# Rescheduling the early gate projections, the first small-weight split, and the placement of the compressed-weight copy and output remainder within a step

A Trainium2 kernel in raw Bass, reviewed for correctness before it was run.

## The reference

~~~python
import numpy as np
import jax
import jax.numpy as jnp
from jax import lax
D_MODEL = 1024
BATCH = 1
SEQ = 512
DEPTH = 2
EPS = 1e-6
ROPE_THETA = 10000.0
NEG = -1e30
TINY = 1e-30
Q_BLOCK = 128
NSA_HEADS = 8
NSA_KV_GROUPS = 2
NSA_HEAD_DIM = 64
CMP_BLOCK = 32
CMP_STRIDE = 16
CMP_HIDDEN = 4 * NSA_HEAD_DIM
SLC_BLOCK = 64
SLC_TOPK = 16
N_LOCAL_FORCED = 2
FORCE_BONUS = 1e4
SLC_Q_BLOCK = 64
WINDOW = 512
MLA_HEADS = 8
MLA_Q_LORA = 256
MLA_KV_LORA = 128
MLA_NOPE = 64
MLA_ROPE = 32
MLA_V = 64
D_FF = 4 * D_MODEL
NSA_Q_COLS = NSA_HEADS * NSA_HEAD_DIM
NSA_KV_COLS = 2 * NSA_KV_GROUPS * NSA_HEAD_DIM
NSA_GATE_COLS = 3 * NSA_HEADS
IN_SPLITS = (NSA_Q_COLS, NSA_KV_COLS, NSA_KV_COLS, NSA_KV_COLS, NSA_GATE_COLS,
             MLA_Q_LORA, MLA_KV_LORA, MLA_ROPE, D_MODEL, D_MODEL)
IN_COLS = sum(IN_SPLITS)
kernel_name = 'hybrid_nsa_mla_gated_block'
def rms_norm(x, g):
    xf = x.astype(jnp.float32)
    y = xf * lax.rsqrt(jnp.mean(xf * xf, axis=-1, keepdims=True) + EPS)
    return (y * g.astype(jnp.float32)).astype(x.dtype)
def rope(x, pos):
    d = x.shape[-1]
    inv = ROPE_THETA ** (-jnp.arange(0, d, 2, dtype=jnp.float32) / d)
    ang = pos.astype(jnp.float32)[:, None] * inv[None, :]
    cos, sin = jnp.cos(ang), jnp.sin(ang)
    x1, x2 = jnp.split(x.astype(jnp.float32), 2, axis=-1)
    out = jnp.concatenate([x1 * cos - x2 * sin, x1 * sin + x2 * cos], axis=-1)
    return out.astype(x.dtype)
def masked_softmax(s, mask):
    sf = jnp.where(mask, s.astype(jnp.float32), NEG)
    m = jnp.max(sf, axis=-1, keepdims=True)
    e = jnp.where(mask, jnp.exp(sf - m), 0.0)
    p = e / jnp.maximum(jnp.sum(e, axis=-1, keepdims=True), TINY)
    return p.astype(s.dtype)
def split_cols(t):
    offsets = np.cumsum(np.array(IN_SPLITS))[:-1].tolist()
    return jnp.split(t, offsets, axis=-1)
def overlap_matrix(n_cmp, n_slc):
    start = np.arange(n_cmp) * CMP_STRIDE
    sel = np.arange(n_slc) * SLC_BLOCK
    lo = np.maximum(start[:, None], sel[None, :])
    hi = np.minimum(start[:, None] + CMP_BLOCK, sel[None, :] + SLC_BLOCK)
    return (np.clip(hi - lo, 0, None) / CMP_BLOCK).astype(np.float32)
_gather_bg = jax.vmap(jax.vmap(lambda t, i: t[i]))
def nsa_attention(q_flat, kv_cmp, kv_slc, kv_win, gate_logits, cmp_pe, cmp_w1, cmp_w2, pos):
    B, S, _ = q_flat.shape
    G, R, hd = NSA_KV_GROUPS, NSA_HEADS // NSA_KV_GROUPS, NSA_HEAD_DIM
    scale = hd ** -0.5
    q = rope(q_flat.reshape(B, S, G, R, hd).transpose(0, 2, 3, 1, 4), pos)
    def split_kv(kv):
        a = kv.reshape(B, S, 2, G, hd).transpose(2, 0, 3, 1, 4)
        return rope(a[0], pos), a[1]
    k_c, v_c = split_kv(kv_cmp)
    k_s, v_s = split_kv(kv_slc)
    k_w, v_w = split_kv(kv_win)
    n_cmp = (S - CMP_BLOCK) // CMP_STRIDE + 1
    blk_idx = jnp.arange(n_cmp)[:, None] * CMP_STRIDE + jnp.arange(CMP_BLOCK)[None, :]
    def compress(t, j):
        tb = t[:, :, blk_idx] + cmp_pe[j]
        h = jax.nn.silu(tb.reshape(B, G, n_cmp, CMP_BLOCK * hd) @ cmp_w1[j])
        return h @ cmp_w2[j]
    kc = compress(k_c, 0)
    vc = compress(v_c, 1)
    cmp_end = jnp.arange(n_cmp) * CMP_STRIDE + CMP_BLOCK - 1
    cmp_mask = cmp_end[None, :] <= pos[:, None]
    s_cmp = jnp.einsum('bgrsd,bgnd->bgrsn', q, kc) * scale
    p_cmp = masked_softmax(s_cmp, cmp_mask)
    o_cmp = jnp.einsum('bgrsn,bgnd->bgrsd', p_cmp, vc)
    n_slc = S // SLC_BLOCK
    k_top = min(SLC_TOPK, n_slc)
    ov = jnp.asarray(overlap_matrix(n_cmp, n_slc))
    imp = jnp.einsum('bgrsn,nj->bgsj', p_cmp.astype(jnp.float32), ov)
    blk = jnp.arange(n_slc)[None, :]
    cur = (pos // SLC_BLOCK)[:, None]
    causal = blk <= cur
    forced = (blk == 0) | ((cur - blk >= 0) & (cur - blk < N_LOCAL_FORCED))
    score = jnp.where(causal, imp + jnp.where(forced, FORCE_BONUS, 0.0), NEG)
    vals, sel_idx = lax.top_k(score, k_top)
    sel_ok = vals > 0.5 * NEG
    QS = SLC_Q_BLOCK
    nq = S // QS
    qc = jnp.moveaxis(q.reshape(B, G, R, nq, QS, hd), 3, 0)
    ic = jnp.moveaxis(sel_idx.reshape(B, G, nq, QS, k_top), 2, 0)
    okc = jnp.moveaxis(sel_ok.reshape(B, G, nq, QS, k_top), 2, 0)
    pc = pos.reshape(nq, QS)
    def slc_block(args):
        qb, ib, okb, tb = args
        tok = (ib[..., None] * SLC_BLOCK + jnp.arange(SLC_BLOCK)).reshape(
            ib.shape[:-1] + (ib.shape[-1] * SLC_BLOCK,))
        kg = _gather_bg(k_s, tok)
        vg = _gather_bg(v_s, tok)
        mask = jnp.repeat(okb, SLC_BLOCK, axis=-1) & (tok <= tb[:, None])
        s = jnp.einsum('bgrqd,bgqtd->bgrqt', qb, kg) * scale
        p = masked_softmax(s, mask[:, :, None])
        return jnp.einsum('bgrqt,bgqtd->bgrqd', p, vg)
    o_slc = lax.map(slc_block, (qc, ic, okc, pc))
    o_slc = jnp.moveaxis(o_slc, 0, 3).reshape(B, G, R, S, hd)
    nb = S // Q_BLOCK
    pad = ((0, 0), (0, 0), (WINDOW, 0), (0, 0))
    band = jnp.arange(nb)[:, None] * Q_BLOCK + jnp.arange(Q_BLOCK + WINDOW)[None, :]
    kband = jnp.moveaxis(jnp.pad(k_w, pad)[:, :, band], 2, 0)
    vband = jnp.moveaxis(jnp.pad(v_w, pad)[:, :, band], 2, 0)
    kpos = band - WINDOW
    qw = jnp.moveaxis(q.reshape(B, G, R, nb, Q_BLOCK, hd), 3, 0)
    pw = pos.reshape(nb, Q_BLOCK)
    def win_block(args):
        qb, kb, vb, tq, tk = args
        diff = tq[:, None] - tk[None, :]
        mask = (tk[None, :] >= 0) & (diff >= 0) & (diff < WINDOW)
        s = jnp.einsum('bgrqd,bgkd->bgrqk', qb, kb) * scale
        p = masked_softmax(s, mask)
        return jnp.einsum('bgrqk,bgkd->bgrqd', p, vb)
    o_win = lax.map(win_block, (qw, kband, vband, pw, kpos))
    o_win = jnp.moveaxis(o_win, 0, 3).reshape(B, G, R, S, hd)
    g = jax.nn.sigmoid(gate_logits).reshape(B, S, 3, G, R).transpose(2, 0, 3, 4, 1)[..., None]
    o = g[0] * o_cmp + g[1] * o_slc + g[2] * o_win
    return o.transpose(0, 3, 1, 2, 4).reshape(B, S, NSA_HEADS * hd)
def mla_attention(cq, ckv, k_rope_raw, q_norm, kv_norm, w_uq, w_ukv, pos):
    B, S, _ = cq.shape
    H = MLA_HEADS
    dq = MLA_NOPE + MLA_ROPE
    q = (rms_norm(cq, q_norm) @ w_uq).reshape(B, S, H, dq).transpose(0, 2, 1, 3)
    q = jnp.concatenate([q[..., :MLA_NOPE], rope(q[..., MLA_NOPE:], pos)], axis=-1)
    kv = (rms_norm(ckv, kv_norm) @ w_ukv).reshape(B, S, H, MLA_NOPE + MLA_V).transpose(0, 2, 1, 3)
    k_nope, v = kv[..., :MLA_NOPE], kv[..., MLA_NOPE:]
    k_pe = rope(k_rope_raw[:, None], pos)
    k = jnp.concatenate([k_nope, jnp.broadcast_to(k_pe, (B, H, S, MLA_ROPE))], axis=-1)
    scale = dq ** -0.5
    nb = S // Q_BLOCK
    qc = jnp.moveaxis(q.reshape(B, H, nb, Q_BLOCK, dq), 2, 0)
    pc = pos.reshape(nb, Q_BLOCK)
    def blk(args):
        qb, tq = args
        s = jnp.einsum('bhqd,bhkd->bhqk', qb, k) * scale
        p = masked_softmax(s, tq[:, None] >= pos[None, :])
        return jnp.einsum('bhqk,bhkd->bhqd', p, v)
    o = jnp.moveaxis(lax.map(blk, (qc, pc)), 0, 2).reshape(B, H, S, MLA_V)
    return o.transpose(0, 2, 1, 3).reshape(B, S, H * MLA_V)
def setup_inputs(seed: int = 0) -> dict:
    key = jax.random.key(seed)
    ks = jax.random.split(key, 20)
    L = DEPTH
    hd = NSA_HEAD_DIM
    def nrm(k, shape, scale):
        return jax.random.normal(k, shape, jnp.float32) * scale
    def gain(k, shape):
        return 1.0 + nrm(k, shape, 0.02)
    return {
        'x': nrm(ks[0], (BATCH, SEQ, D_MODEL), 1.0),
        'attn_norm': gain(ks[1], (L, D_MODEL)),
        'w_in': nrm(ks[2], (L, D_MODEL, IN_COLS), D_MODEL ** -0.5),
        'cmp_pe': nrm(ks[3], (L, 2, CMP_BLOCK, hd), 0.1),
        'cmp_w1': nrm(ks[4], (L, 2, CMP_BLOCK * hd, CMP_HIDDEN), (CMP_BLOCK * hd) ** -0.5),
        'cmp_w2': nrm(ks[5], (L, 2, CMP_HIDDEN, hd), CMP_HIDDEN ** -0.5),
        'nsa_w_o': nrm(ks[6], (L, NSA_Q_COLS, D_MODEL), NSA_Q_COLS ** -0.5),
        'mla_q_norm': gain(ks[7], (L, MLA_Q_LORA)),
        'mla_kv_norm': gain(ks[8], (L, MLA_KV_LORA)),
        'mla_w_uq': nrm(ks[9], (L, MLA_Q_LORA, MLA_HEADS * (MLA_NOPE + MLA_ROPE)), MLA_Q_LORA ** -0.5),
        'mla_w_ukv': nrm(ks[10], (L, MLA_KV_LORA, MLA_HEADS * (MLA_NOPE + MLA_V)), MLA_KV_LORA ** -0.5),
        'mla_w_o': nrm(ks[11], (L, MLA_HEADS * MLA_V, D_MODEL), (MLA_HEADS * MLA_V) ** -0.5),
        'w_out': nrm(ks[12], (L, D_MODEL, D_MODEL), D_MODEL ** -0.5),
        'mlp_norm': gain(ks[13], (L, D_MODEL)),
        'w_up': nrm(ks[14], (L, D_MODEL, D_FF), D_MODEL ** -0.5),
        'w_down': nrm(ks[15], (L, D_FF, D_MODEL), D_FF ** -0.5),
        'final_norm': gain(ks[16], (D_MODEL,)),
    }
def reference(x, attn_norm, w_in, cmp_pe, cmp_w1, cmp_w2, nsa_w_o, mla_q_norm, mla_kv_norm,
              mla_w_uq, mla_w_ukv, mla_w_o, w_out, mlp_norm, w_up, w_down, final_norm):
    S = x.shape[1]
    pos = jnp.arange(S, dtype=jnp.int32)
    for l in range(DEPTH):
        xn = rms_norm(x, attn_norm[l])
        (nsa_q, kv_c, kv_s, kv_w, nsa_g, cq, ckv, k_rope_raw,
         gate_a, gate_b) = split_cols(xn @ w_in[l])
        o_a = nsa_attention(nsa_q, kv_c, kv_s, kv_w, nsa_g, cmp_pe[l], cmp_w1[l], cmp_w2[l], pos)
        o_b = mla_attention(cq, ckv, k_rope_raw, mla_q_norm[l], mla_kv_norm[l],
                            mla_w_uq[l], mla_w_ukv[l], pos)
        merged = (jax.nn.sigmoid(gate_a) * (o_a @ nsa_w_o[l])
                  + jax.nn.sigmoid(gate_b) * (o_b @ mla_w_o[l]))
        x = x + merged @ w_out[l]
        hn = rms_norm(x, mlp_norm[l])
        x = x + jnp.square(jax.nn.relu(hn @ w_up[l])) @ w_down[l]
    return rms_norm(x, final_norm)
_drawn_inputs = setup_inputs
def setup_inputs(seed=0):
    import zlib
    import numpy as np
    out = dict(_drawn_inputs(seed))
    spreads = {}
    factors = {'attn_norm': 8.0,
     'cmp_pe': 2.711,
     'mla_q_norm': 8.0,
     'mla_kv_norm': 8.0,
     'final_norm': 2.846}
    for name, (base, spread) in spreads.items():
        noise = np.random.default_rng([zlib.crc32(name.encode()), seed]).standard_normal(out[name].shape)
        drawn = base * np.exp(spread * noise) if base else spread * noise
        out[name] = jnp.asarray(drawn.astype(out[name].dtype))
    for name, factor in factors.items():
        out[name] = (out[name] * factor).astype(out[name].dtype)
    return out
~~~

## The kernel before

This version passed the check below.

Parts that the change does not touch are left out, as marked.

~~~python
from contextlib import ExitStack
import concourse.bass as bass
from concourse import mybir
F32 = mybir.dt.float32
R32 = mybir.dt.float32r
BF16 = mybir.dt.bfloat16
ACT = mybir.ActivationFunctionType
ALU = mybir.AluOpType
AX = mybir.AxisListType
P = 128
L = 2
S = 512
D = 1024
KT = D // P
QT = S // P
HD = 64
HEADS = 8
PAIRS = HEADS // 2
N_CMP = (S - 32) // 16 + 1
NC = 32
EPS = 1e-6
TINY = 1e-30
NSA_SCALE = HD ** -0.5
MLA_SCALE = 96 ** -0.5
NGATE = 2 * KT
PREFIX = [("KC", 0), ("VC", 0), ("KS", 0), ("V", 0), ("KW", 0), ("V", 1), ("Q", 0), ("CQ", 0), ("Q", 1), ("CQ", 1),
          ("W1", 0), ("CQ", 2), ("W1", 1), ("Q", 2), ("W1", 2), ("MISC", 0), ("W1", 3), ("Q", 3), ("W1", 4), ("GATE", 0),
          ("GATE", 1), ("W1", 5), ("W2K", 0), ("GATE", 2), ("W1", 6), ("GATE", 3), ("W1", 7), ("GATE", 4), ("W2V", 0)]
FIRST_GATE, EARLY = 5, 12
DURING = [("GATE", i) for i in range(FIRST_GATE, EARLY)] + [("MLA", 0)] + [("GATE", i) for i in range(EARLY, NGATE)]
LATE = [("MLA", 1), ("MLA", 2), ("WA", 0), ("MLA", 3), ("WA", 1), ("WA", 2), ("WA", 3)]
UNITS = PREFIX + DURING + LATE
UNIT = {item: u for u, item in enumerate(UNITS)}
U_WB = len(UNITS)
U_OUT = U_WB + KT // 2
U_MLP = U_OUT + KT
QUARTERS = 4
U_QUARTER = 2 * KT
NU = U_MLP + QUARTERS * U_QUARTER
SMALL_UNITS = ("W1", "W2K", "W2V")
SMALL = [u for u, item in enumerate(UNITS) if item[0] in SMALL_UNITS]
BIG = [u for u in range(NU) if u not in SMALL]
SN = {u: n for n, u in enumerate(SMALL)}
BN = {u: b for b, u in enumerate(BIG)}
NS, NB = len(SMALL), len(BIG)
BN.update({NU + b: NB + b for b in range(2)})
SMALL_AT = {("Q", 1): [0], ("CQ", 1): [1], ("CQ", 2): [2], ("Q", 2): [3], ("MISC", 0): [4], ("Q", 3): [5],
            ("GATE", 1): [7], ("GATE", 2): [8], ("GATE", 3): [9]}
def earlier(u):
    if u in SN:
        return SMALL[SN[u] - 2] if SN[u] >= 2 else -1
    return BIG[BN[u] - 2] if BN[u] >= 2 else BN[u] - 2
WUSED0 = 2
NSA_JOBS = [(t, e, br, qt) for t in range(PAIRS) for e in range(2) for br in range(2) for qt in reversed(range(QT))]
MLA_JOBS = [(t, e, 0, qt) for t in range(PAIRS) for e in range(2) for qt in reversed(range(QT))]
JOBS = NSA_JOBS + MLA_JOBS
NJ, NSA_NJ = len(JOBS), len(NSA_JOBS)
NHP = NJ // QT
NHEAD = 2 * HEADS
PT_STEP = 384
PT_LEN = 3 * PT_STEP + S
LAG_SUM, LAG_T, LAG_SPLIT, LAG_PV, LAG_O = 2, 4, 5, 6, 7
STEPS = NJ + LAG_O + 2
LATE_AT = {STEPS - 5: [0, 2], STEPS - 4: [1, 3], STEPS - 3: [4, 5]}
LATE_ROW = {m: j + 1 for m, j in ((2, NJ - 5), (3, NJ - 4), (4, NJ - 3), (5, NJ - 1))}
PROB_ROWS = [0, 1, 2, 3, 6]
PIECES = 4
FILL = {i: [] for i in range(STEPS)}
FILL[10].append((("WT", 0), 0))
FILL[12].append((("WT", 1), 0))
for n in range(len(DURING) * PIECES):
    at = max(n - 1, 0) if n < PIECES else n - 1 + n // PIECES if n < 3 * PIECES else 14 + (n - 3 * PIECES) * 6 // 5
    FILL[at].append((DURING[n // PIECES], n % PIECES))
for item, steps in ((("MLA", 1), (65, 66, 67, 71)), (("MLA", 2), (73, 74, 75, 78)), (("WA", 0), (76, 77, 79, 80)),
                    (("MLA", 3), (81, 82, 83, 86)), (("WA", 1), (84, 85, 87, 88)), (("WA", 2), (90, 91, 93, 94)),
                    (("WA", 3), (96, 97, 98, 99))):
    for piece, i in enumerate(steps):
        FILL[i].append((item, piece))
FIRST_STEP = {item: min(i for i in FILL if (item, 0) in FILL[i]) for item in DURING + LATE}
LAST_STEP = {item: max(i for i in FILL if any(item == x for x, _ in FILL[i])) for item in DURING + LATE}
SPLIT_STEP = {}
for u in range(UNIT[DURING[0]] + 1, U_WB + 2):
    SPLIT_STEP[u] = max(FIRST_STEP[UNITS[u - 1]] if u <= U_WB else 0,
                        max([LAST_STEP.get(UNITS[v], -1) + 1 for v in BIG if v < min(u, U_WB) and (u - v) % 2 == 0], default=0))
def tile_of(item, piece):
    name, i = item
    if name == "MLA":
        return [("MQ", i, 0), ("MQ", i, 1), ("MK", i, 0), ("MV", i, 0)][piece]
    if name == "WA":
        return ("A", 2 * i + piece // 2)
    return item
def ends(item, piece):
    return not (item[0] == "GATE" and piece < PIECES - 1 or item[0] == "WA" and piece % 2 == 0)
FIRST_TILES = [("KC", 0), ("VC", 0), ("KS", 0), ("KW", 0), ("Q", 0), ("CQ", 0), ("Q", 1), ("CQ", 1), ("CQ", 2), ("Q", 2),
               ("CM", 0), ("MISC", 0), ("CB", 0), ("CB", 1), ("GT", 0), ("Q", 3), ("HT", 0), ("GATE", 0), ("GATE", 1),
               ("W2K", 0), ("GATE", 2), ("CS", 0), ("GATE", 3), ("CS", 1), ("GATE", 4), ("HT", 1), ("W2V", 0)]
ENDED = [(i, tile_of(*piece)) for i in range(STEPS) for piece in FILL[i] if ends(*piece)]
TILES = FIRST_TILES + [t for _, t in ENDED]
TILE = {t: g for g, t in enumerate(TILES)}
G_OUT = len(TILES)
G_MLP = G_OUT + KT
NG = G_MLP + QUARTERS * U_QUARTER
GFREE0 = KT + 4
EMPTY = {}
for i, t in ENDED:
    EMPTY[t] = max([i + 1] + list(EMPTY.values()))
EMPTY_AT = {i: [t for t in EMPTY if EMPTY[t] == i] for i in range(-2, STEPS + 1)}
BANK = {t: g % 4 for g, t in enumerate(FIRST_TILES)}
for t in (("HT", 1), ("W2V", 0), ("WT", 0), ("WT", 1)):
    BANK[t] = 5
shared = [t for _, t in ENDED if t[0] != "WT"]
for n, t in enumerate(shared):
    BANK[t] = (n + 1 + BANK["GATE", FIRST_GATE - 1]) % 2
LAST_BANKS = [0, 1, 4, 5]
BANKS = [BANK[t] for t in TILES] + [LAST_BANKS[n % 4] for n in range(NG - G_OUT)]
BEFORE = [max([h for h in range(g) if BANKS[h] == BANKS[g]],
              default=max([-len(LAST_BANKS)] + [h - NG for h in range(NG) if BANKS[h] == BANKS[g]])) for g in range(NG)]
LAST_T = [max(g for g, t in enumerate(FIRST_TILES) if BANK[t] == 2 + i) for i in range(2)]
ROPED = [("KC", 0), ("KS", 0), ("KW", 0), ("Q", 0), ("Q", 1), ("Q", 2), ("Q", 3)]
PR_ATTN, PR_MLP, PR_QN, PR_KVN, PR_PE, NPAR = 0, 8, 16, 18, 19, 51
QK_AFTER = [NSA_NJ // 2, NSA_NJ, NSA_NJ + 8, NSA_NJ + 16]
V_AFTER = [8, NSA_NJ // QT, NSA_NJ // QT + 2, NSA_NJ // QT + 4]
MHI, MLO = {}, {}
for i in range(STEPS):
    for t in EMPTY_AT[i] + EMPTY_AT[i - 1]:
        if (t[0] in ("MK", "MV")) == (t in EMPTY_AT[i]) and t[0] in ("MQ", "MK", "MV"):
            MHI[t] = len(MHI)
    for name, p in DURING + LATE:
        if name == "MLA" and p < 2:
            if FIRST_STEP[name, p] == i:
                MHI["PE", p] = len(MHI)
            if FIRST_STEP[name, p] == i - 1:
                MLO["PE", p] = len(MLO)
    for t in EMPTY_AT[i - 2]:
        if t[0] == "MQ":
            MLO[t] = len(MLO)
NMHI, NMLO = len(MHI), len(MLO)
AREA = 10240
# ... lines 139 to 149 left out
def build(nc, units, units_n, params, x_in, tables, cf32, cmasks, gates_dram, out):
    ctx = ExitStack()
    with ctx:
        def sb(name, shape, dt):
            return ctx.enter_context(nc.sbuf_tensor(name, shape, dt))
        def bank(name):
            return ctx.enter_context(nc.psum_tensor(name, [P, 512], F32))
        def sem(name):
            return ctx.enter_context(nc.semaphore(name))
# ... lines 159 to 164 left out
        with nc.sbuf_tensor("csq", [P, 3, S], F32) as csq:
            pass
        pcT = sb("pcT", [P, 2, 2, S], R32)
        with nc.sbuf_tensor("narrow", [P, 2, 2, 1024], R32) as narrow:
            with nc.sbuf_tensor("stage_n", [P, 2, 1024], F32) as stage_n:
                pass
        cn = sb("cn", [P, 2, 3, S], R32)
        on = sb("on", [P, 2, 3, S], R32)
        vblk = sb("vblk", [P, 2, 4, P], R32)
        F = sb("F", [P, 8, S], F32)
        E = sb("E", [P, 6, S], F32)
        Y = sb("Y", [P, 2, S], F32)
# ... lines 177 to 192 left out
        QS = area[:, 0:4096].rearrange("p (h n) -> p h n", h=HEADS)
        KN = area[:, 4096:8192].rearrange("p (g b c n) -> p b g c n", b=2, g=2, c=2)
        VN = area[:, 8192:10240].rearrange("p (t b g n) -> p t b g n", t=QT, b=2, g=2)
        MQ = area[:, 0:4096].rearrange("p (s e c n) -> p s e c n", s=2, e=2, c=2)
        MK = area[:, 4096:8192].rearrange("p (s e c n) -> p s e c n", s=2, e=2, c=2)
        MV = [pcT[:, 0, :, :].rearrange("p c n -> p (c n)").rearrange("p (t e n) -> p t e n", t=QT, e=2),
              area[:, 8192:9216].rearrange("p (t e n) -> p t e n", t=QT, e=2)]
        H = area[:, 0:8192].rearrange("p (c m n) -> p c m n", c=2, m=KT)
        PT = area_b[:, :].rearrange("p (s c n) -> p s c n", s=2, c=2)
        TB = area_b[:, 0:4096].rearrange("p (k j c n) -> p k j c n", k=2, j=16, c=2)
        HK = area_b[:, 4096:4352].rearrange("p (c j n) -> p c j n", c=2, j=2)
        kcmp = area_b[:, S + PT_STEP:S + PT_STEP + 4 * NC].rearrange("p (c n) -> p c n", c=2)
        HV = area_b[:, 4352:5376].rearrange("p (c j g n) -> p c j g n", c=2, j=2, g=2)
# ... lines 206 to 210 left out
        G = [bank("G0"), bank("G1")]
        SB = [bank("S0"), bank("S1")]
        TP = [bank("T0"), bank("T1")]
        O = [bank("O0"), bank("O1")]
        PS = G + TP + O
# ... lines 216 to 253 left out
        def tp_view(i, qt):
            return TP[i][:, 0:(qt + 1) * P].rearrange("p (k n) -> p k n", n=P)
        def closes(j):
            t, e, br, qt = JOBS[j]
            if qt > 0 or (j < NSA_NJ and br == 0):
                return None
            return (0 if j < NSA_NJ else HEADS) + 2 * t + e
        def o_place(n, c):
# ... lines 262 to 348 left out
        def _(pool):
# ... lines 350 to 356 left out
            with pool.Fori(0, L) as l:
# ... lines 358 to 387 left out
                def mla_key_rest(p, scaled):
                    pool.wait_ge(s_scl, l * NJ + scaled)
                    u = max(v for v in SPLIT_STEP if SPLIT_STEP[v] <= FIRST_STEP["MLA", p])
                    split_done(pool, l, u)
                    pool.wait_ge(s_mhi, l * NMHI + (MHI["PE", p] + 1))
# ... lines 393 to 422 left out
                for i in range(STEPS):
                    for u in SPLIT_STEP:
                        if SPLIT_STEP[u] == i - 1:
                            split_lo(u)
                    if i % 2 == 0 and 0 <= i - LAG_SUM < NJ:
                        scale(i - LAG_SUM)
                        scale(i - LAG_SUM + 1)
                    j = i - LAG_O - 2
                    if 0 <= j < NJ - 1 and closes(j) is not None:
                        done = [u for u in SPLIT_STEP if SPLIT_STEP[u] < i]
                        if done:
                            split_done(pool, l, max(done))
                        output_rest(closes(j), min((i - LAG_SUM) // 2 * 2 + 2, NJ))
                    for p in range(2):
                        if FIRST_STEP["MLA", p] == i - 1:
                            mla_key_rest(p, (i - LAG_SUM) // 2 * 2 + 2)
                    for m in range(KT):
                        if EMPTY["A", m] == i + 4:
                            load_gate(m)
                    for t in EMPTY_AT[i - 2]:
                        if t[0] == "GATE":
                            store_gate(t[1])
# ... lines 445 to 460 left out
        def _(act):
# ... lines 462 to 485 left out
            with act.Fori(0, L) as l:
# ... lines 487 to 540 left out
                def c_square(c):
                    emptied(("CQ", c))
                    act.activation(csq[:, c, :], E[:, c, :], ACT.Square).then_inc(s_csq, 1)
                def c_root():
# ... lines 545 to 580 left out
                def compressed_exp(i):
                    act.wait_ge(s_kpe, l + 1)
                    act.wait_ge(s_cmax, l * 2 + (i + 1))
                    act.activation(E[:, 3 + i, :], F[:, 4 + i, :], ACT.Exp).then_inc(s_cexp, 1)
                def compressed_hi(gr):
                    act.wait_ge(s_cT, l * 2 + (gr + 1))
                    act.activation(pcT[:, gr, 0, :], g_tile(("WT", gr))[:, :], ACT.Copy).then_inc(s_cThi, 1)
                def probs_hi(j):
                    hp, qt = j // QT, JOBS[j][3]
# ... lines 590 to 633 left out
                for u, item in enumerate(PREFIX):
                    name, i = item
                    if u in BN and item != ("GATE", FIRST_GATE - 1):
                        split_hi(l, BIG[BN[u] + 2])
                    if u == 0:
# ... lines 639 to 648 left out
                    if item == ("V", 1):
                        v_hi()
                        k_hi(1)
                    if item == ("CQ", 0):
                        q_hi(0)
                    if item == ("CQ", 1):
                        q_hi(1)
                    if name == "CQ":
                        c_square(i)
                    if item == ("Q", 2):
                        c_root()
                    if name == "MISC":
                        q_hi(2)
                        swap_key()
                    if item == ("Q", 3):
                        nsa_gates()
                        hidden_copy(0)
                        hidden_tanh(0)
                    if item in ROPED:
                        swap(ROPED.index(item))
                    if item == ("GATE", 0):
                        hidden_hi(0)
                        split_hi(l, UNIT["W2K", 0])
                        q_hi(3)
                    if item == ("GATE", 2):
                        kc_hi()
                    if item == ("W1", 7):
                        hidden_copy(1)
                        hidden_tanh(1)
                    if name == "GATE":
                        gate_tanh(i)
                    for n in SMALL_AT.get(item, []):
                        split_hi(l, SMALL[n])
                act.wait_ge(s_cspread, l * 2 + 2)
                for i in range(STEPS):
                    if 0 <= i - LAG_SPLIT < NJ:
                        probs_hi(i - LAG_SPLIT)
                    for t in EMPTY_AT[i]:
                        if t[0] == "MK":
                            mla_k(t[1])
                        if t[0] == "MV":
                            mla_v(t[1])
                    if i < NJ:
                        exps(i)
                    if i == 0:
                        hidden_hi(1)
                    if i in (2, 4):
                        compressed_exp(i // 4)
                    if i == 3:
                        vc_hi()
                    for t in EMPTY_AT[i]:
                        if t[0] == "WT":
                            compressed_hi(t[1])
                    for t in EMPTY_AT[i - 1]:
                        if t[0] == "GATE":
                            gate_tanh(t[1])
                        if t[0] == "MQ":
                            mla_q(t[1], t[2])
                    j = i - LAG_O
                    if 0 <= j < NJ and closes(j) is not None:
                        output_hi(j, closes(j))
                    for u in SPLIT_STEP:
                        if SPLIT_STEP[u] == i:
                            split_hi(l, u)
                    for p in range(PAIRS):
                        if FIRST_STEP["MLA", p] == i:
                            mla_begin(p)
                    if 10 <= i < 13:
                        c_hi(i - 10)
                for m in range(KT):
                    if m % 2 == 0:
                        split_hi(l, U_WB + m // 2 + 2)
                    act.wait_ge(s_mg, l * KT + (m + 1))
                    act.activation(H[:, 0, m, :], F[:, 6 + m % 2, :], ACT.Copy).then_inc(s_mghi, 1)
                for m in range(KT):
                    split_hi(l, U_OUT + m + 2)
                    square(l * 2 + 1, m, l * NG + (G_OUT + m + 1 + GFREE0), par[:, PR_MLP + m:PR_MLP + m + 1])
                def up(f):
                    for m in range(KT):
                        if isinstance(f, int) and m == 0:
                            root(l * 2 + 1)
                        split_hi(l, U_MLP + m + 2, f)
                        if isinstance(f, int) and m == 0:
                            spread(l * 2 + 1)
                        act.wait_ge(s_gfree, l * NG + f * U_QUARTER + (G_MLP + m + 1 + GFREE0))
                        act.activation(H[:, 0, m, :], Y[:, m % 2, :], ACT.Square).then_inc(s_hhi, 1)
                up(0)
                with act.Fori(0, QUARTERS - 1) as f:
                    for m in range(KT):
                        split_hi(l, U_MLP + KT + m + 2, f)
                    up(f + 1)
                for m in range(KT):
# ... lines 741 to 745 left out
        def _(dve):
# ... lines 747 to 779 left out
            with dve.Fori(0, L) as l:
# ... lines 781 to 832 left out
                def key_products():
                    own(("MISC", 0))
                    dve.tensor_tensor(kpe[64:128, :], E[64:128, 5, :], tabM[64:128, :], ALU.mult).then_inc(s_pe1, 1)
                def key_sum():
# ... lines 837 to 894 left out
                def compressed_max(i):
                    dve.wait_ge(s_cs, l * 2 + (i + 1))
                    sc = g_tile(("CS", i))[:, :].rearrange("p (a n) -> p a n", n=NC)
                    chain.mark(dve.tensor_reduce(small[:, i, 0:16], sc, AX.X, ALU.max, negate=True))
                    chain.wait()
                    dve.wait_ge(s_kl, l * 2 + 2)
# ... lines 901 to 905 left out
                def compressed_weights(i, part):
# ... lines 907 to 913 left out
                    elif part == 1:
                        chain.wait()
                        chain.mark(dve.tensor_reduce(tot, e3, AX.X, ALU.add))
                        chain.wait()
                        chain.mark(dve.tensor_scalar(tot, tot, TINY, None, ALU.max))
                        chain.wait()
                        chain.mark(dve.reciprocal(tot, tot))
# ... lines 921 to 928 left out
                def compressed_lo(gr):
                    dve.wait_ge(s_cThi, l * 2 + (gr + 1))
                    dve.tensor_tensor(pcT[:, gr, 1, :], g_tile(("WT", gr))[:, :], pcT[:, gr, 0, :], ALU.subtract)\
                        .then_inc(s_gfree, 1)
                def max_of(i):
                    w = (JOBS[i][3] + 1) * P
                    dve.wait_ge(s_scores, l * NJ + (i + 1))
                    dve.tensor_reduce(nmx[:, i % 4:i % 4 + 1], SB[i % 2][:, 0:w], AX.X, ALU.max, negate=True)\
                        .then_inc(s_max, 1)
                def sums_of(j):
                    dve.wait_ge(s_exp, l * NJ + (j + 2))
                    dve.reciprocal(rsum[:, j % 8:j % 8 + 2], sums[:, j % 4:j % 4 + 2]).then_inc(s_rsum, 1)
                def probs_lo(j):
                    slot, qt = (j // QT) % 2, JOBS[j][3]
                    dve.wait_ge(s_phi, l * NJ + (j + 1))
                    dve.tensor_tensor(pt_view(slot, 1, qt), tp_view(j % 2, qt), pt_view(slot, 0, qt), ALU.subtract)\
                        .then_inc(s_plo, 1)
                def output_lo(n):
                    half_ = slice(64 * (n % 2), 64 * (n % 2) + 64)
                    dve.wait_ge(s_ohi, l * NHEAD + (n + 1))
# ... lines 949 to 992 left out
                dve.tensor_copy(par[:, 0:PR_QN], par_all[:, bass.ds(l * NPAR, PR_QN)])
                dve.tensor_scalar(par[:, PR_QN:PR_KVN], par_all[:, bass.ds(l * NPAR + PR_QN, 2)], MLA_SCALE, None, ALU.mult)
                dve.tensor_copy(par[:, PR_KVN:NPAR], par_all[:, bass.ds(l * NPAR + PR_KVN, NPAR - PR_KVN)]).then_inc(s_par, 1)
                dve.wait_ge(s_par, l + 1)
                norm_diagonals(l * 2)
                for u, item in enumerate(PREFIX):
# ... lines 999 to 1006 left out
                    if name == "VC":
                        evac(item, item, E[:, 0, :])
                    if name == "CQ":
                        if i == 0:
                            dve.wait_ge(s_cc, l * 2 + 2)
                        if i == 1:
                            dve.wait_ge(s_tb, l * 2 + 2)
                        evac(item, item, E[:, i, :])
                    if name == "MISC":
                        evac(item, item, E[:, 5, :])
                        key_products()
# ... lines 1018 to 1021 left out
                    if name == "GATE":
                        if i >= 2:
                            dve.wait_ge(s_gst[i % 2], l * (16 * KT) + 16 * (i // 2))
                        evac(item, item, Y[:, i % 2, :])
                    if 0 < u and u in BN and item != ("GATE", FIRST_GATE - 1):
                        split_lo(l, BIG[BN[u] + 2])
                    if name == "VC":
# ... lines 1029 to 1032 left out
                        blocks(1)
                    if name == "KW":
                        blocks_lo(1)
                    if item == ("V", 1):
                        v_lo()
                    if item == ("CQ", 0):
                        q_lo(0)
                    if item == ("CQ", 1):
                        q_lo(1)
                    if item == ("W1", 2):
                        c_diagonals()
                    if name == "MISC":
                        q_lo(2)
                        key_sum()
                        for c in range(3):
                            c_norm(c)
                    if item == ("Q", 3):
                        nsa_gates()
                        hidden_sum(0)
                        hidden(0)
                    if item in ROPED:
                        rotated(ROPED.index(item))
                    if item == ("GATE", 0):
                        split_lo(l, UNIT["W2K", 0])
                        q_lo(3)
                    if item == ("W1", 7):
                        hidden_sum(1)
                        hidden(1)
                    if item in (("GATE", 3), ("GATE", 4)):
                        compressed_max(i - 3)
                    for n in SMALL_AT.get(item, []):
                        split_lo(l, SMALL[n])
                for i in range(STEPS):
                    if i < NJ:
                        max_of(i)
                    if i % 2 == 0 and 0 <= i - LAG_SUM < NJ:
                        sums_of(i - LAG_SUM)
                    if 0 <= i - LAG_SPLIT < NJ:
                        probs_lo(i - LAG_SPLIT)
                    j = i - LAG_O - 1
                    if 0 <= j < NJ and closes(j) is not None:
                        output_lo(closes(j))
                    if i == 0:
                        hidden_lo(1)
                    if i == 3:
                        vc_lo()
                    for t in EMPTY_AT[i]:
                        name = t[0]
                        if name == "WT":
                            compressed_lo(t[1])
                        if name == "GATE":
                            dve.wait_ge(s_gst[t[1] % 2], l * (16 * KT) + 16 * (t[1] // 2))
                            evac(t, t, Y[:, t[1] % 2, :])
                        if name == "MQ":
                            mla_rotate(t[1], t[2])
                        if name == "MK":
                            mla_k(t[1])
                        if name == "MV":
                            mla_v(t[1])
                        if name == "A":
                            gated_half(t[1])
                    if 4 <= i < 10:
                        compressed_weights((i - 4) // 3, (i - 4) % 3)
                    if 11 <= i < 14:
                        c_lo(i - 11)
                for m in range(KT):
                    if m % 2 == 0:
                        dve.wait_ge(s_first, l * 8 + (4 + m // 2 + 1))
                    else:
                        dve.wait_ge(s_wused, l * NU + (U_WB + m // 2 + 1 + WUSED0))
                    late_gate_here(dve, l, m)
                    dve.scalar_tensor_tensor(F[:, 4 + m % 2, :], late_gate[m % 6], 1.0, b_tile(m)[:, :], ALU.add, ALU.mult)\
                        .then_inc(s_mab, 1)
                    if m > 0:
                        merged_lo(m - 1)
                    if m == KT - 2:
                        split_lo(l, U_OUT + 1)
                    dve.wait_ge(s_mab, l * KT + (m + 1))
                    own(("A", m))
                    dve.tensor_tensor(F[:, 6 + m % 2, :], F[:, 4 + m % 2, :], half_out[m], ALU.add).then_inc(s_mg, 1)
                merged_lo(KT - 1)
                for m in range(KT):
                    dve.wait_ge(s_wused, l * NU + (U_OUT + m + 1 + WUSED0))
                    dve.scalar_tensor_tensor(x[:, m, :], last_tile(m)[:, :], 0.5, x[:, m, :], ALU.mult, ALU.add)\
                        .then_inc(s_gfree, 1)
                    split_lo(l, U_OUT + m + 2)
                    norm_sum(l * 2 + 1, m, par[:, PR_MLP + m:PR_MLP + m + 1])
                def up(f):
                    for m in range(KT):
                        if isinstance(f, int) and m == 0:
                            norm_diagonals(l * 2 + 1)
                            split_lo(l, U_MLP + m + 2, f)
                            dve.wait_ge(s_rs, l * 2 + 2)
                        dve.wait_ge(s_wused, l * NU + f * U_QUARTER + (U_MLP + m + 1 + WUSED0))
                        dve.scalar_tensor_tensor(Y[:, m % 2, :], last_tile(m)[:, :], 0.0, rs[:, :], ALU.max, ALU.mult)\
                            .then_inc(s_gfree, 1)
                        if not (isinstance(f, int) and m == 0):
                            split_lo(l, U_MLP + m + 2, f)
                        dve.wait_ge(s_hhi, l * (QUARTERS * KT) + f * KT + (m + 1))
                        dve.wait_ge(s_hsq, l * (QUARTERS * KT) + f * KT + (m + 1))
                        dve.tensor_tensor(H[:, 1, m, :], F[:, m % 2, :], H[:, 0, m, :], ALU.subtract).then_inc(s_hlo, 1)
# ... lines 1134 to 1151 left out
        def _(pe):
# ... lines 1153 to 1158 left out
            def rows(t, k):
                return lambda c: t[:, c, k, :]
            def tile(dst, u, t, first=None):
                for k in range(KT):
                    if first is not None:
                        first(k)
                    ins = three(dst, wtile(u, k), rows(t, k), k == 0, k == KT - 1)
# ... lines 1166 to 1175 left out
            with pe.Fori(0, L) as l:
# ... lines 1177 to 1180 left out
                def emptied(t):
                    pe.wait_ge(s_gfree, l * NG + (TILE[t] + 1 + GFREE0))
                def project(item, first=None):
                    unit(UNIT[item])
                    free(item)
                    tile(g_tile(item)[:, :], UNIT[item], xg, first)
                def values_of(hf):
                    u = UNIT["V", hf]
                    unit(u)
                    for tt in range(QT):
                        dst = SB[tt // 2][:, 256 * (tt % 2):256 * (tt % 2) + 256]
                        for k in range(4):
                            a, b = rows(xg, 4 * hf + k), wtile(u, k, 256)
                            cols = slice(tt * P, (tt + 1) * P)
                            pe.matmul(dst, a(0)[:, cols], b(0), start=hf == 0 and k == 0 and tt % 2 == 0, stop=False,
                                      skip_group_check=True)
                            pe.matmul(dst, a(0)[:, cols], b(1), start=False, stop=False, skip_group_check=True)
                            ins = pe.matmul(dst, a(1)[:, cols], b(0), start=False, stop=hf == 1 and k == 3,
                                            skip_group_check=True)
                    ins.then_inc(s_wused, 1)
# ... lines 1201 to 1208 left out
                def hidden(i):
# ... lines 1210 to 1213 left out
                    for c in range(4):
                        j = 4 * (i % 4) + c
                        for b in range(2):
                            ins = pe.matmul(O[kind][:, 0:256], TB[:, kind, j, :, :].rearrange("p c n -> p (c n)"), wtile(u, c, 256)(b),
                                            start=j == 0 and b == 0, stop=j == 15 and b == 1)
                    ins.then_inc(s_wused, 1)
                def hidden_T(kind):
# ... lines 1221 to 1244 left out
                def compressed_scores(i, piece):
# ... lines 1246 to 1251 left out
                    for h in (2 * (piece % 4), 2 * (piece % 4) + 1):
                        for c in range(2):
                            pe.matmul(dst[:, q2 * 256 + h * NC:q2 * 256 + (h + 1) * NC],
                                      QS[:, h, qt * P:(qt + 1) * P], kcmp[:, c, (h // 4) * NC:(h // 4 + 1) * NC],
                                      start=(piece == 0 and h == 0 and c == 0), stop=False, skip_group_check=True)
                    if piece % 4 == 3:
                        ins = pe.matmul(dst[:, q2 * 256:(q2 + 1) * 256], identb,
# ... lines 1259 to 1262 left out
                def weights_T(gr):
                    free(("WT", gr))
                    pe.wait_ge(s_cw, l * 2 + 2)
                    for qt in range(QT):
                        cols = (qt % 2) * 256 + gr * P
                        ins = pe.transpose(g_tile(("WT", gr))[:, qt * P:(qt + 1) * P], E[:, 3 + qt // 2, cols:cols + P],
                                           ident)
                    ins.then_inc(s_cT, 1)
# ... lines 1271 to 1285 left out
                def gate(i, piece):
# ... lines 1287 to 1290 left out
                    for k in (2 * piece, 2 * piece + 1):
                        ins = three(dst, wtile(u, k), rows(xg, k), k == 0, k == KT - 1)
                    if piece == PIECES - 1:
                        ins.then_inc(s_wused, 1)
                def mla(p, piece):
# ... lines 1296 to 1312 left out
                def gate_ahead(i):
                    project(("GATE", i), (lambda k: compressed_scores(i - 3, k)) if i in (3, 4) else None)
                for item in PREFIX:
                    name, i = item
# ... lines 1317 to 1332 left out
                    elif name == "VC":
                        project(item, lambda k: spread(l * 2) if k == 5 else None)
                    else:
                        project(item)
                    if item == ("Q", 2):
                        c_mean_squares()
                    if item == ("MISC", 0):
                        c_spread(0)
                        c_spread(1)
# ... lines 1342 to 1371 left out
                def values(j):
# ... lines 1373 to 1375 left out
                    dst = O[n % 2]
                    opens = kt == QT - 1 and br == 0
                    pe.wait_ge(s_plo, l * NJ + (j + 1))
                    if opens and n == 1:
                        emptied(("WT", 1))
                    if opens and n >= 2:
                        pe.wait_ge(s_ofree, l * NHEAD + (n - 1))
                    if opens and not nsa and e == 0:
                        emptied(("MV", t, 0))
                    if nsa and br == 1 and kt == 0:
                        gr, b = t // 2, 2 * (t % 2) + e
                        emptied(("WT", gr))
                        for c in range(2):
                            pe.matmul(dst[:, :], vblk[:, gr, b, :], pcT[:, gr, c, :], start=False, stop=False,
                                      skip_group_check=True)
                    v = VN[:, kt, br, t // 2, :] if nsa else MV[t % 2][:, kt, e, :]
                    for c in range(2):
                        ins = pe.matmul(dst[:, kt * P:S], v, PT[:, slot, c, kt * S:(kt + 1) * S - kt * P],
                                        start=opens and c == 0, stop=closes(j) is not None and c == 1,
                                        skip_group_check=True)
                    if kt == 0:
# ... lines 1397 to 1476 left out
                def up(f):
                    for m in range(KT):
                        u = U_MLP + m
                        split_done(pe, l, u, f)
                        pe.wait_ge(s_gfree, l * NG + f * U_QUARTER + (G_MLP + m + 1 + GFREE0 - 4))
                        before = None
                        if isinstance(f, int) and m == 0:
                            before = lambda k: pe.wait_ge(s_xlo, l * 16 + (8 + k + 1))
                        if isinstance(f, int) and m == 1:
                            before = lambda k: spread(l * 2 + 1) if k == 5 else None
                        tile(last_tile(m)[:, :], u, xg, before)
                        if isinstance(f, int) and m == 0:
                            mean_square(l * 2 + 1)
                def down(f):
                    for m in range(KT):
# ... lines 1492 to 1494 left out
                        tile(last_tile(m)[:, :], u, H,
                             (lambda k: pe.wait_ge(s_hlo, l * (QUARTERS * KT) + f * KT + (k + 1))) if m == 0 else None)
                up(0)
                with pe.Fori(0, QUARTERS - 1) as f:
# ... lines 1499 to 1507 left out
def _units(w):
# ... lines 1509 to 1512 left out
    for l in range(L):
# ... lines 1514 to 1525 left out
        put(UNIT["VC", 0], _columns(wi, r(640, 768)))
        put(UNIT["MISC", 0], _columns(wi, np.concatenate([r(1280, 1304), r(1264, 1304), r(1688, 1720), r(1704, 1720), r(1688, 1704)])))
        for t in range(2):
            put(UNIT["CQ", t], _columns(wi, r(1304 + 128 * t, 1432 + 128 * t)))
# ... lines 1530 to 1581 left out
def kernel(**inputs):
# ... lines 1583 to 1594 left out
    ins = {k: nc.dram_tensor(k, v.shape, mb.dt.from_np(v.dtype), kind="ExternalInput").ap() for k, v in arrays.items()}
    gates = nc.dram_tensor("gates", (2 * KT, P, S), mb.dt.float32, kind="Internal").ap()
    out = nc.dram_tensor("out", (KT, P, S), mb.dt.float32, kind="ExternalOutput").ap()
# ... lines 1598 to 1601 left out
~~~

## The change

The first attention steps have no transposes or value products yet, so the tensor engine has room there. The change packs three gate projections into steps 0 to 7 through `FIRST_STEPS` and spreads the remaining pieces evenly up to step 58. It also splits the first `W1` unit one prefix item earlier, and issues the scalar engine's compressed-weight copy before that step's exponentials. The vector engine now empties projection banks before it takes the output remainder, so that banks come free sooner.

~~~diff
--- before.py
+++ after.py
@@ -43,9 +43,9 @@
 SN = {u: n for n, u in enumerate(SMALL)}
 BN = {u: b for b, u in enumerate(BIG)}
 NS, NB = len(SMALL), len(BIG)
 BN.update({NU + b: NB + b for b in range(2)})
-SMALL_AT = {("Q", 1): [0], ("CQ", 1): [1], ("CQ", 2): [2], ("Q", 2): [3], ("MISC", 0): [4], ("Q", 3): [5],
+SMALL_AT = {("CQ", 0): [0], ("CQ", 1): [1], ("CQ", 2): [2], ("Q", 2): [3], ("MISC", 0): [4], ("Q", 3): [5],
             ("GATE", 1): [7], ("GATE", 2): [8], ("GATE", 3): [9]}
 def earlier(u):
     if u in SN:
         return SMALL[SN[u] - 2] if SN[u] >= 2 else -1
@@ -64,13 +64,14 @@
 LATE_AT = {STEPS - 5: [0, 2], STEPS - 4: [1, 3], STEPS - 3: [4, 5]}
 LATE_ROW = {m: j + 1 for m, j in ((2, NJ - 5), (3, NJ - 4), (4, NJ - 3), (5, NJ - 1))}
 PROB_ROWS = [0, 1, 2, 3, 6]
 PIECES = 4
+FIRST_STEPS = [0, 0, 1, 1, 2, 2, 3, 3, 4, 5, 6, 7]
 FILL = {i: [] for i in range(STEPS)}
 FILL[10].append((("WT", 0), 0))
 FILL[12].append((("WT", 1), 0))
 for n in range(len(DURING) * PIECES):
-    at = max(n - 1, 0) if n < PIECES else n - 1 + n // PIECES if n < 3 * PIECES else 14 + (n - 3 * PIECES) * 6 // 5
+    at = FIRST_STEPS[n] if n < 3 * PIECES else 10 + (n - 3 * PIECES) * 11 // 8
     FILL[at].append((DURING[n // PIECES], n % PIECES))
 for item, steps in ((("MLA", 1), (65, 66, 67, 71)), (("MLA", 2), (73, 74, 75, 78)), (("WA", 0), (76, 77, 79, 80)),
                     (("MLA", 3), (81, 82, 83, 86)), (("WA", 1), (84, 85, 87, 88)), (("WA", 2), (90, 91, 93, 94)),
                     (("WA", 3), (96, 97, 98, 99))):
@@ -687,8 +688,11 @@
                         if t[0] == "MK":
                             mla_k(t[1])
                         if t[0] == "MV":
                             mla_v(t[1])
+                    for t in EMPTY_AT[i]:
+                        if t[0] == "WT":
+                            compressed_hi(t[1])
                     if i < NJ:
                         exps(i)
                     if i == 0:
                         hidden_hi(1)
@@ -696,10 +700,9 @@
                         compressed_exp(i // 4)
                     if i == 3:
                         vc_hi()
                     for t in EMPTY_AT[i]:
-                        if t[0] == "WT":
-                            compressed_hi(t[1])
+                        pass
                     for t in EMPTY_AT[i - 1]:
                         if t[0] == "GATE":
                             gate_tanh(t[1])
                         if t[0] == "MQ":
@@ -1068,11 +1071,8 @@
                     if i % 2 == 0 and 0 <= i - LAG_SUM < NJ:
                         sums_of(i - LAG_SUM)
                     if 0 <= i - LAG_SPLIT < NJ:
                         probs_lo(i - LAG_SPLIT)
-                    j = i - LAG_O - 1
-                    if 0 <= j < NJ and closes(j) is not None:
-                        output_lo(closes(j))
                     if i == 0:
                         hidden_lo(1)
                     if i == 3:
                         vc_lo()
@@ -1090,8 +1090,11 @@
                         if name == "MV":
                             mla_v(t[1])
                         if name == "A":
                             gated_half(t[1])
+                    j = i - LAG_O - 1
+                    if 0 <= j < NJ and closes(j) is not None:
+                        output_lo(closes(j))
                     if 4 <= i < 10:
                         compressed_weights((i - 4) // 3, (i - 4) % 3)
                     if 11 <= i < 14:
                         c_lo(i - 11)
~~~

## The check

The check is the build for the chip, then a run in the instruction-level simulator with its race detector on. The run must end, and the outputs must be finite and agree with the reference within bounds. The ways it can end:

A. it passes
B. a data race: two accesses to the same memory (SBUF, PSUM or DRAM) that nothing orders, a PSUM bank conflict among them
C. a semaphore race: a wait that different increments can meet, or an increment or clear that is not ordered with a wait and can change what the wait sees
D. deadlock or hang: instructions wait on each other for ever, whether the build finds the cycle, the simulator stops, or the run times out
E. NaN or inf turns up in an output or on the way
F. wrong values: finite, but they differ from the reference by more than the check allows
G. a read of memory that was never written or still holds another tile's data, or an access out of bounds
H. the build refuses the kernel: no space, an operand or instruction that the hardware rules do not allow, or a check of the builder such as low-precision accumulation
I. the chip stops the program with an error

## The review, before the run

**New schedule.** GATE5 runs at steps 0,0,1,1, GATE6 at 2,2,3,3 and GATE7 at 4 to 7. GATE8 runs at 10,11,12,14, MLA0 at 32,33,34,36 and GATE15 ends at 58. `SPLIT_STEP`, `ENDED`, `EMPTY`, `TILE`, `BEFORE`, `MHI` and `MLO` are all derived from `FILL`, so they move with it.

**Weight slots.** The splits fall at GATE6 0, GATE7 2, GATE8 4, GATE9 10, GATE10 15, GATE11 21, MLA0 26 and GATE12 32.
- Each split comes after the last piece of the unit two earlier: GATE7 at 2 after GATE5 at 1, GATE8 at 4 after GATE6 at 3, GATE10 at 15 after GATE8 at 14.
- Pool splits one step later. That is still before first use: GATE6 at pool step 1 and PE step 2, GATE7 at 3 and 4.

**Banks 0 and 1.** The parity sequence is unchanged.
- GATE6 follows GATE4, and GATE7 at step 4 follows GATE5, emptied at step 2.
- GATE8 at 10 follows GATE6, emptied at 4. MK at 34 follows MQ(0,0), emptied at 33.

**Least trusted: `s_gfree` order at steps 2 and 3.** `FIRST_TILES` ends with HT1 (25) and W2V (26), and GATE5 is 27. GATE5 now has `EMPTY` 2, so its evacuation precedes `vc_lo()` at step 3. The increments come as HT1, GATE5, W2V, out of tile order.
- Threshold 28 (plus offsets), which GATE7's bank and `gate_tanh(5)` need, is reached only after both. On ACT, `vc_hi()` precedes `gate_tanh` in step 3, so `vc_lo` is not blocked.
- Threshold 27, for WT0's reuse of bank 5, could be met by GATE5. However, `weights_T` also waits `s_cw`, which comes from vector work after `vc_lo`. PE has also passed 28 for GATE7.
- From GATE6 the count is exact again, and `emptied(("WT", gr))` still covers `vblk`.

**`s_wused`, W2V (28) against GATE5 (29).** The PE step that issues W2V is not shown. If it is step 2, the increments swap. The GATE5 evacuation then simply waits for W2V. `vc_hi` would be ordered through `exps(3)`, hence scores 3, provided PE issues those after W2V. This is the main residual risk.

**Bank 5.** WT0 is written at 10 and emptied at 11, WT1 at 12 and 13. Head 1 opens at step 14 behind `emptied(("WT", 1))`.

**`compressed_hi` before `exps`.** At ACT step 11 it needs PE step 10, which needs vector step 9. At 13 it needs PE step 12, which needs `compressed_lo(0)` at 11. Neither needs the exponentials of the same step.

**`output_lo` after the tile loop.** It runs at steps 15, 23, … 71, then 75, 79, … 103. Tiles emptied in those steps (GATE8 at 15, GATE11 at 31, MQ(2,1) at 75, MV at 79 and 87, MQ(3,1) at 83, A5 at 95) depend on earlier PE steps, and the MV tiles also on the same ACT step. None depends on that `output_lo`. Head n reopens its bank at step 8n+6 and head n−2 is released at 8n−1. The MLA heads have three steps of slack.

**Y buffers.** GATE5 needs gates 1 and 3 stored, and GATE6 at step 4 needs gate 4, a prefix gate. GATE7 at 8 needs gate 5, stored by Pool at step 4.

**MLA0 one step earlier.** `QK_AFTER[0]` is 32. ACT reaches `mla_begin(0)` after `exps(32)`, so scores 0 to 31 are finished. `mla_key_rest` at pool step 33 asks `s_scl` for 32, and scales 0 to 31 were issued by step 32. The split it waits for was issued just before. MV keeps step 37.

**Small split at `("CQ", 0)`.** `W1` 0 follows CQ1 in `UNITS`, and CQ1 is split in that same item. For SMALL[0], `earlier` is −1, so all of the previous layer's units must be used. That guards the overlap of `narrow` with `cn` and `on`. The order among small units is unchanged.

**Numerics, shapes and dtypes** are untouched. The empty `pass` loop does nothing.

Chances: A 74%, B 8%, C 4%, D 7%, E 1%, F 3%, G 2%, H 1%, I 0%.
Forecast: A

## The result

The version passed the check.

## An earlier try

An earlier version of this change deadlocked:

~~~text
DeadlockException: Deadlock detected!
simulate(): machine quiescent with 24 timeline(s) still parked — deadlock:
  core 0 I-10178: parked on SemWait { wait: SyncWait { sync_type: semaphore, id: 115, ant_name: Some("s_wlo0"), wait_mode: sem_ge_reg, wait_value: None, wait_reg: Some("SP_tmp_393") }, receive_overhead_ns: 0 }
  core 0 I-2401: parked on SemWait { wait: SyncWait { sync_type: semaphore, id: 190, ant_name: Some("s_pv"), wait_mode: sem_ge_reg, wait_value: None, wait_reg: Some("Activation_tmp_2397") }, receive_overhead_ns: 4 }
  core 0 I-4463: parked on SemWait { wait: SyncWait { sync_type: semaphore, id: 195, ant_name: Some("s_mhi"), wait_mode: sem_ge_reg, wait_value: None, wait_reg: Some("DVE_tmp_4460") }, receive_overhead_ns: 7 }
  core 0 I-4465: parked on DeviceAcquire { device: Engine { engine: DVE, component: WAIT_STAGE }, role: OTHER, parts: DeviceParts { mask: 65535, mode: 0 } }
  core 0 I-7415: parked on DeviceAcquire { device: Engine { engine: PE, component: WAIT_STAGE }, role: OTHER, parts: DeviceParts { mask: 65535, mode: 0 } }
[cut]
~~~

From that version to this one:

~~~diff
--- before.py
+++ after.py
@@ -64,19 +64,19 @@
 LATE_AT = {STEPS - 5: [0, 2], STEPS - 4: [1, 3], STEPS - 3: [4, 5]}
 LATE_ROW = {m: j + 1 for m, j in ((2, NJ - 5), (3, NJ - 4), (4, NJ - 3), (5, NJ - 1))}
 PROB_ROWS = [0, 1, 2, 3, 6]
 PIECES = 4
 FIRST_STEPS = [0, 0, 1, 1, 2, 2, 3, 3, 4, 5, 6, 7]
 FILL = {i: [] for i in range(STEPS)}
 FILL[10].append((("WT", 0), 0))
 FILL[12].append((("WT", 1), 0))
 for n in range(len(DURING) * PIECES):
-    at = FIRST_STEPS[n] if n < 3 * PIECES else 10 + (n - 3 * PIECES) * 13 // 10
+    at = FIRST_STEPS[n] if n < 3 * PIECES else 10 + (n - 3 * PIECES) * 11 // 8
     FILL[at].append((DURING[n // PIECES], n % PIECES))
 for item, steps in ((("MLA", 1), (65, 66, 67, 71)), (("MLA", 2), (73, 74, 75, 78)), (("WA", 0), (76, 77, 79, 80)),
                     (("MLA", 3), (81, 82, 83, 86)), (("WA", 1), (84, 85, 87, 88)), (("WA", 2), (90, 91, 93, 94)),
                     (("WA", 3), (96, 97, 98, 99))):
     for piece, i in enumerate(steps):
         FILL[i].append((item, piece))
 FIRST_STEP = {item: min(i for i in FILL if (item, 0) in FILL[i]) for item in DURING + LATE}
 LAST_STEP = {item: max(i for i in FILL if any(item == x for x, _ in FILL[i])) for item in DURING + LATE}
 SPLIT_STEP = {}
~~~

## Which parts matter

Each of these was run through the same check:

- the change without its part at lines 47 to 47 (from `SMALL_AT = {("Q", 1): [0], ("CQ", 1): [1], ("CQ", 2): [2], ("Q", 2): [`) of the kernel before: passed the check
- the change without its part at lines 72 to 72 (from `at = max(n - 1, 0) if n < PIECES else n - 1 + n // PIECES if n < 3 * P`) of the kernel before: passed the check

## Why

**What the earlier try decides.** It differs from this version only in the spacing `* 13 // 10` against `* 11 // 8`. MLA 0 is the eighth item of `DURING`, so its pieces are n = 28 to 31.
- Earlier try: 16, 17, 18 and 19 times 13 // 10 give 20, 22, 23, 24, so steps 30, 32, 33, 34. The tile `("MV", 0, 0)` is emptied at step 35.
- This version: the same numbers times 11 // 8 give 22, 23, 24, 26, so steps 32, 33, 34, 36. The tile is emptied at step 37, as in the kernel before, whose pieces lie at 33 to 36.

`MV[0]` lies on `pcT[:, 0, :, :]`. Its last NSA reader is `values` for job 31 (t=1, e=1, br=1, qt=0), through `pcT[:, gr, c, :]` with gr 0. With `LAG_PV` 6 that is PE step 37. `V_AFTER[0]` is 8 and 8 · `QT` is 32 jobs, so it fits a wait on `s_pv` for jobs 0 to 31. The wait itself is in lines left out.

**The cycle in the earlier try, in code order.**
- ACT at step 35 issues `probs_hi(30)`, then `mla_v(0)`. `probs_hi(31)` belongs to step 36, behind it in the same stream.
- DVE at step 35 issues `probs_lo(30)`, then its own `mla_v(0)`. `probs_lo(31)` belongs to step 36, also behind.
- `values(31)` belongs to PE step 37 and stands behind `pe.wait_ge(s_plo, l * NJ + (j + 1))`.

ACT waits for PE's `values(31)`, which needs `probs_lo(31)`, which needs `probs_hi(31)`, which sits behind ACT's wait. The dump agrees: Activation is parked on `s_pv` and DVE on `s_mhi`. It does not name the call that parked.

In this version ACT waits at step 37, after `probs_hi(32)`. Both halves of job 31 were issued at step 36, so PE can go on.

**Order of `s_gfree` around step 2.** GATE 5 (tile 27) is now emptied at step 2, before `vc_lo()` (W2V, tile 26) at step 3. On ACT `vc_hi()` precedes `gate_tanh(5)` in step 3, so a wait for both increments does not hold up `vc_lo`. A `gate_tanh` placed before `vc_hi` would wait for an increment that needs `vc_hi`: not run.

**Weight slots.** `SPLIT_STEP` is the larger of the first step of the unit before it and `LAST_STEP` of the unit two earlier plus one. GATE 7 is split at 2 after GATE 5 ends at 1, and GATE 8 at 4 after GATE 6 ends at 3. Fixed split steps would not have followed the new `FILL`.

**Moved calls.** `compressed_hi` at ACT steps 11 and 13 needs PE steps 10 and 12, not the exponentials it now precedes. `output_lo` now follows the tile loop, and no tile emptied in those steps depends on it.

**Runs with a part left out.** The version with the old `SMALL_AT` passes, and so does the version with the old `at` formula. Neither part is needed for the other parts to pass this check.

**Not settled.** Whether emptying MV at step 36 would pass is not run. The two call moves were not run alone. The bodies of `mla_v`, `mla_begin`, `gate_tanh`, `vc_hi`, `vc_lo` and the PE step loop are in lines left out, so their waits and increments and PE's order within a step are inferred.

## On a chip

No run on a chip is shown. The simulator follows the written-bits that `values` relies on when it opens a bank with `start=opens and c == 0` over part of its columns, and this rests on the same `first_mm` rule that the Trainium skill's PSUM page reports as measured on trn2. Whether the new schedule is faster there is shown by nothing above.

## The review in hindsight

The forecast was right. The step that decided it is the last sentence of the MLA 0 paragraph, "MV keeps step 37". The earlier try moved other pieces too, but by the account above this is the step that explains its deadlock.

There is a real flaw: the review states the number without saying what it protects. It checked `QK_AFTER[0]` against the scores but did not work out `V_AFTER[0]`. The shown code had the pieces: `MV` lies on `pcT[:, 0, :, :]`, `values` reads `pcT[:, gr, c, :]` for job 31 at step 31 + `LAG_PV` = 37, and `probs_hi(31)` comes at step 31 + `LAG_SPLIT` = 36. ACT therefore must not reach `mla_v(0)` before it has issued step 36's `probs_hi`. That bound would have rejected emptying at 35 before any run.

The place named as least trusted, the swapped `s_gfree` increments at steps 2 and 3, was worked through soundly and did no harm. The tighter constraint was elsewhere, at the hand-over of `pcT`.

## What to carry to other kernels

When a formula that places work into steps is changed, recompute the step of every piece that takes over a buffer from an earlier phase. For each, find the last reader of the old contents and the step at which each engine issues what that reader needs. An in-order engine that waits for that reader must already have issued its own share, or the wait closes on itself. Here MV emptied at step 35 deadlocked and at step 37 passed, so a spacing that looks smoother is not enough to judge by.
